# A change to a kernel

A Trainium2 kernel in Tile. Each change is traced through the code before it is run; then its result is given, and at the end why.

## The inputs

From the reference program:

~~~python
D_MODEL = 1024
BATCH = 1
SEQ = 1024
DEPTH = 1
DEC_BATCH = 8
DEC_SEQ = 4
PAST_LEN = 2048
PAGE_SIZE = 128
HEAD_DIM = 64
MIX_WIDTH = D_MODEL
ATT_WIDTH = MIX_WIDTH // 2
CONV_DIM = MIX_WIDTH - ATT_WIDTH
N_Q_HEADS = ATT_WIDTH // HEAD_DIM
N_KV_HEADS = 2
GQA_GROUP = N_Q_HEADS // N_KV_HEADS
CONV_GROUPS = CONV_DIM // HEAD_DIM
CONV_WIDTH = 3
WINDOW = 128
BLOCK = 128
N_BUCKETS = 32
MAX_DISTANCE = 128
D_FF = 2816
D_PLE = 256
RMS_EPS = 1e-6
IN_COLS = ATT_WIDTH + 2 * N_KV_HEADS * HEAD_DIM + 3 * CONV_DIM
NEG_INF = -1e30
kernel_name = "hybrid_swa_shortconv_macaron_decoder_step"
_drawn_inputs = setup_inputs
def setup_inputs(seed: int = 0) -> dict:
    key = jax.random.key(seed)
    ks = jax.random.split(key, 32)
    f32 = jnp.float32
    def nrm(k, shape, scale):
        return jax.random.normal(k, shape, f32) * scale
    def gain(k, shape):
        return 1.0 + 0.05 * jax.random.normal(k, shape, f32)
    win = min(WINDOW, PAST_LEN)
    D = D_MODEL
    return {
        "x_prompt": nrm(ks[0], (BATCH, SEQ, D), 1.0),
        "x_sample": nrm(ks[1], (DEC_BATCH, DEC_SEQ, D), 1.0),
        "p_prompt": nrm(ks[2], (DEPTH, BATCH, SEQ, D_PLE), 1.0),
        "p_sample": nrm(ks[3], (DEPTH, DEC_BATCH, DEC_SEQ, D_PLE), 1.0),
        "cache_k": nrm(ks[4], (DEPTH, DEC_BATCH, win, N_KV_HEADS, HEAD_DIM), 1.0),
        "cache_v": nrm(ks[5], (DEPTH, DEC_BATCH, win, N_KV_HEADS, HEAD_DIM), 1.0),
        "state_conv": nrm(ks[6], (DEPTH, DEC_BATCH, CONV_WIDTH - 1, CONV_DIM), 1.0),
        "rel_bias": nrm(ks[7], (N_BUCKETS, N_Q_HEADS), 0.5),
        "g_ffn1": gain(ks[8], (DEPTH, D)),
        "w1_gate": nrm(ks[9], (DEPTH, D, D_FF), D ** -0.5),
        "w1_up": nrm(ks[10], (DEPTH, D, D_FF), D ** -0.5),
        "w1_down": nrm(ks[11], (DEPTH, D_FF, D), D_FF ** -0.5),
        "g_mix": gain(ks[12], (DEPTH, D)),
        "w_in": nrm(ks[13], (DEPTH, D, IN_COLS), D ** -0.5),
        "q_norm": gain(ks[14], (DEPTH, HEAD_DIM)),
        "k_norm": gain(ks[15], (DEPTH, HEAD_DIM)),
        "sinks": nrm(ks[16], (DEPTH, N_Q_HEADS), 1.0),
        "w_conv": nrm(ks[17], (DEPTH, CONV_WIDTH, CONV_DIM), CONV_WIDTH ** -0.5),
        "w_out": nrm(ks[18], (DEPTH, MIX_WIDTH, D), MIX_WIDTH ** -0.5),
        "g_ffn2": gain(ks[19], (DEPTH, D)),
        "w2_gate": nrm(ks[20], (DEPTH, D, D_FF), D ** -0.5),
        "w2_up": nrm(ks[21], (DEPTH, D, D_FF), D ** -0.5),
        "w2_down": nrm(ks[22], (DEPTH, D_FF, D), D_FF ** -0.5),
        "g_ple": gain(ks[23], (DEPTH, D)),
        "w_ple_gate": nrm(ks[24], (DEPTH, D, D), D ** -0.5),
        "w_ple_proj": nrm(ks[25], (DEPTH, D_PLE, D), D_PLE ** -0.5),
    }
def setup_inputs(seed=0):
    import zlib
    import numpy as np
    out = dict(_drawn_inputs(seed))
    spreads = {}
    factors = {'q_norm': 8.0, 'sinks': 8.0, 'g_ffn2': 3.669, 'g_ple': 7.761}
    for name, (base, spread) in spreads.items():
        noise = np.random.default_rng([zlib.crc32(name.encode()), seed]).standard_normal(out[name].shape)
        drawn = base * np.exp(spread * noise) if base else spread * noise
        out[name] = __import__('jax').numpy.asarray(drawn.astype(out[name].dtype))
    for name, factor in factors.items():
        out[name] = (out[name] * factor).astype(out[name].dtype)
    return out
~~~

## The kernel

This version passes the check below. Parts that the changes do not touch are left out, as marked.

~~~python
from contextlib import ExitStack
import concourse.bass as bass
import concourse.tile as tile
from concourse import mybir
from concourse._compat import with_exitstack
F32 = mybir.dt.float32
F32R = mybir.dt.float32r
I32 = mybir.dt.int32
AF = mybir.ActivationFunctionType
ALU = mybir.AluOpType
AX = mybir.AxisListType
P = 128
D = 1024
KT = 8
# ... lines 15 to 79 left out
def tile_decoder_layer(
    ctx, tc, xT, peT, vecs, ident_d, table, onehot, w1gu, w1d, win, wout, w2gu, w2d, wpp, wpg,
    kcT, vc, stT, yT, kwpT, vwp, cvp, kwsT, vws, cvs,
):
# ... lines 84 to 88 left out
    dram = ctx.enter_context(tc.tile_pool(name="dram", bufs=1, space=bass.MemoryType.DRAM))
# ... lines 90 to 110 left out
        return (pool or mm).tile([P, 512], F32, name="ps", tag="ps")
# ... lines 112 to 114 left out
    flags = set()
    def after(d, fn):
        queue.append((now[0] + d, seq[0], fn))
        seq[0] += 1
# ... lines 119 to 121 left out
    def need(flag):
        while flag not in flags:
            run_first()
# ... lines 125 to 156 left out
    def wdone(i):
        assert i == st["done"], (i, st)
        parts.pop(i)
        st["done"] += 1
    def tick(split=True):
        now[0] += 1
        if split and can_split():
            split_one()
        while queue and min(queue)[0] <= now[0]:
            run_first()
# ... lines 167 to 172 left out
    UNIT = {}
# ... lines 174 to 213 left out
    def small_chain(ms, y, n):
        rsqrt_chain((ms, y, small.tile([P, n], F32, name="nt", tag=f"nt{n}", bufs=1 if n > 6 else 2)))
# ... lines 216 to 242 left out
    def norm_r(c, name, s):
        W = CW[c]
        r = small.tile([P, 3], F32, name="pr", tag=f"pr{c}", bufs=1)
        def sums():
# ... lines 247 to 255 left out
            small_chain(ms, r, 3)
# ... lines 257 to 270 left out
    def proj(u, c):
        wh, wl = wget(u)
        ps = psb()
        W = CW[c]
        pairs = [(wh[:, k * P:(k + 1) * P], wl[:, k * P:(k + 1) * P], xnh[c][k], xnl[c][k]) for k in KORD]
        mm_group(ps, W, pairs)
        return ps
# ... lines 278 to 380 left out
        sub, add = ALU.subtract, ALU.add
# ... lines 382 to 518 left out
    def n_stat(c):
# ... lines 520 to 534 left out
        small_chain(ms.rearrange("p h i -> p (h i)"), r.rearrange("p h i -> p (h i)"), 6)
# ... lines 536 to 679 left out
        def put(self, ps, up, h, first=False):
# ... lines 681 to 774 left out
    bs_d = dram.tile([P, 2, 132], F32, name="bs_d")
    def bias_table():
# ... lines 777 to 780 left out
        ps = psb(sm)
# ... lines 782 to 785 left out
        flat = tb_d.rearrange("h m -> (h m)")
        nc.gpsimd.dma_start(out=rep_d, in_=flat.unsqueeze(0).broadcast_to([P, PITCH]))
# ... lines 788 to 846 left out
    pe_split(qraw, qh, ql, s1)
    for m in range(4, 8):
        for c in range(2):
            pe_group(m, c)
    for k in range(KT):
        n_square(1, k)
    def chunk1_steps(g):
        return [lambda: n_stat(1)] + [lambda kp=kp, j=j: n_y(1, kp, g, j) for j in range(2) for kp in range(2)]
    def norm_hook(g, xm):
        def hook(r, ch):
            for m in (r, r + 4):
                if ch == 0:
                    prep(0, m, g)
            for c in ((0,), (1, 2))[ch]:
                for m in (r, r + 4):
                    square(c, m)
            if ch and xm:
                for m in (r, r + 4):
                    nc.sync.dma_start(out=xm_d[:, m], in_=X[m])
        return hook
    def first_units(U, name, g, evac):
        nst = [norm_r(c, name, 9) for c in range(3)]
        def preps(c, n):
            for k in KORD[4 * n:4 * n + 4]:
                prep(c, k, g)
        def group(u, c):
            ps = proj(U + u, c)
            if c == 2:
                wdone(U + u)
            tick(c == 2)
            return ps
        a = group(0, 0)
        nst[0][0]()
        split_next()
        b = group(1, 0)
        nst[0][1]()
        preps(1, 0)
        evac(0, 0, a)
        evac(1, 0, b)
        split_next()
        a = group(2, 0)
        preps(1, 1)
        nst[1][0]()
        evac(2, 0, a)
        a = group(3, 0)
        nst[1][1]()
        evac(3, 0, a)
        for u in range(4):
            a = group(u, 1)
            if u < 2:
                preps(2, u)
            if u in (1, 2):
                nst[2][u - 1]()
            evac(u, 1, a)
        for u in range(4):
            evac(u, 2, group(u, 2))
    dp = Down(w1d, xin, norm_hook(GM, True), 4)
    dp.run(gate_up(w1gu, G1, lw1, chunk1_steps(G1), dp))
    mix = [at("mix", MIXAT[c], KT * CW[c]).rearrange("p (k w) -> p k w", k=KT) for c in range(3)]
    U0 = UNIT["win"]
    ks = [slot(0, [P, 1056], F32R, "ks0"), slot(10, [P, 1056], F32R, "ks1")]
    kend = at("kend", 31520, 160)
    vtm = slot(1, [P, 8, P], F32, "vtm")
    vsm = at("vsm", 44864, P, rows=NS)
    bias = [slot(2 + kv, [P, 4, 256], F32, f"bias{kv}") for kv in range(2)]
    kct = slot(6, [P, 8, P], F32, "kct")
    vct = slot(8, [P, 8, P], F32, "vct")
    misc = at("misc", 31008, 512)
    bs = misc[:, 0:264].rearrange("p (k w) -> p k w", k=2)
    qs = misc[:, 264:392].rearrange("p (i t) -> p i t", t=NS)
    bn = misc[:, 392:456].rearrange("p (k b t) -> p k b t", k=2, t=4)
    sst = at("sst", 14592, 64).rearrange("p (i b s) -> p i b s", i=4, b=8)
    rep_f = rep_d.rearrange("q m -> (q m)")
    rows = rep_f[127:127 + 127 * (PITCH - 1)].rearrange("(q r) -> q r", r=PITCH - 1)
    lastrow = rep_f[127 + 127 * (PITCH - 1):]
    for h in range(8):
        o = h * TBL
        nc.gpsimd.dma_start(out=bias[h // 4][:127, h % 4], in_=rows[:, o:o + 256])
        nc.gpsimd.dma_start(out=bias[h // 4][127:128, h % 4], in_=lastrow[o:o + 256].unsqueeze(0))
        nc.gpsimd.dma_start(
            out=bs_d[(h % 4) * NS:(h % 4 + 1) * NS, h // 4].rearrange("(b t) k -> b t k", t=4),
# ... lines 928 to 938 stand in the diff
        kg = wtile("kg")
        sq = wtile("ksq")
        nc.vector.tensor_tensor(out=kg[:, :W], in0=ps[:, :W], in1=rbc("nm", c), op=ALU.mult)
        nc.scalar.activation(out=sq[:, :W], in_=kg[:, :W], func=AF.Square)
        def stat():
            p2 = psb(sm)
            ms = small.tile([P, 3, 2], F32, name="kms", tag="kms")
            r = small.tile([P, 3, 2], F32, name="kr", tag="kr")
            nc.vector.memset(ms, 1.0)
            for i, o, n in tiles_of(c):
                nc.tensor.matmul(p2[:n, 2 * i:2 * i + 2], lhsT=sq[:, o:o + n], rhs=bo, start=True, stop=True)
            nf = 3 if c < 2 else 2
            nc.vector.tensor_scalar(out=ms[:, :nf], in0=p2[:, :2 * nf].rearrange("p (i h) -> p i h", h=2), scalar1=1.0 / 64, scalar2=EPS, op0=ALU.mult, op1=ALU.add)
            if nf < 3:
                nc.vector.tensor_scalar(out=ms[:NS, 2], in0=p2[:NS, 4:6], scalar1=1.0 / 64, scalar2=EPS, op0=ALU.mult, op1=ALU.add)
            small_chain(ms.rearrange("p i h -> p (i h)"), r.rearrange("p i h -> p (i h)"), 6)
            def bc():
                p3 = psb(sm)
                for i, o, n in tiles_of(c):
                    for kv in range(2):
                        nc.tensor.matmul(p3[kv * 64:(kv + 1) * 64, o:o + n], lhsT=r[:n, i, kv:kv + 1].broadcast_to([n, 64]), rhs=ident[:n, :n], start=True, stop=True)
                nc.vector.scalar_tensor_tensor(out=kg[:, :W], in0=kg[:, :W], scalar=vec[:, GK:GK + 1], in1=p3[:, :W], op0=ALU.mult, op1=ALU.mult)
                sl = slice(CS[c], CS[c] + W)
                for kv in range(2):
                    own, other = HALF[kv], HALF[1 - kv]
                    nc.scalar.copy(out=ks[kv][own, sl], in_=kg[own, :W])
                    nc.vector.tensor_tensor(out=ks[kv][other, sl], in0=kg[own, :W], in1=ks[kv][own, sl].bitcast(F32), op=ALU.subtract)
                flags.add(("k", c))
                if c == 2:
                    nc.scalar.copy(out=kend, in_=kg[:, 128:288])
                    nc.sync.dma_start(out=kwpT, in_=kend[:, 0:P])
                    nc.sync.dma_start(out=kwsT[:, :, 124:128], in_=kend[:, P:].rearrange("p (b s) -> p b s", s=4))
            after(2, bc)
        after(2, stat)
    def v_evac(c, ps):
        W = CW[c]
        vT = wtile("vT")
        nc.vector.tensor_tensor(out=vT[:, :W], in0=ps[:, :W], in1=rbc("nm", c), op=ALU.mult)
        def tr():
            p2 = psb(sm)
            for i, o, n in tiles_of(c):
                nc.tensor.transpose(out=p2[:n, o:o + P], in_=vT[:, o:o + n], identity=ident)
            nf = 3 if c < 2 else 2
            nc.scalar.copy(out=vtm[:, 3 * c:3 * c + nf], in_=p2[:, :nf * P].rearrange("p (i d) -> p i d", d=P))
            flags.add(("v", c))
            if c == 2:
                nc.scalar.copy(out=vsm, in_=p2[:NS, 256:384])
                nc.sync.dma_start(out=vwp, in_=vtm[:, 7])
                for b in range(8):
                    nc.sync.dma_start(out=vws[b, 124:128], in_=vsm[4 * b:4 * b + 4])
        after(2, tr)
    msq = at("msq", 14656, 72).rearrange("p (t i h) -> p t i h", t=9, i=4)
    rq = at("rq", 14728, 72).rearrange("p (t i h) -> p t i h", t=9, i=4)
    nc.vector.memset(msq, 1.0)
    def q_evac(i, c, ps):
        W = CW[c]
        sq = wtile("qsq")
        z = wtile("qz")
        nc.vector.tensor_tensor(out=z[:, :W], in0=ps[:, :W], in1=rbc("nm", c), op=ALU.mult)
        nc.scalar.activation(out=sq[:, :W], in_=z[:, :W], func=AF.Square)
        nc.scalar.activation(out=mix[c][:, i], in_=z[:, :W], func=AF.Identity, scale=vec[:, GQ:GQ + 1])
        def stat():
            p2 = psb(sm)
            for t, o, n in tiles_of(c):
                nc.tensor.matmul(p2[:n, 2 * t:2 * t + 2], lhsT=sq[:, o:o + n], rhs=bo, start=True, stop=True)
            nf = 3 if c < 2 else 2
            nc.vector.tensor_scalar(out=msq[:, 3 * c:3 * c + nf, i], in0=p2[:, :2 * nf].rearrange("p (t h) -> p t h", h=2), scalar1=1.0 / 64, scalar2=EPS, op0=ALU.mult, op1=ALU.add)
# ... lines 1006 to 1016 stand in the diff
        for i in range(4):
            for kv in range(2):
                nc.tensor.matmul(p2[kv * 64:(kv + 1) * 64, i * NS:(i + 1) * NS], lhsT=rq[:NS, 8, i, kv:kv + 1].broadcast_to([NS, 64]), rhs=ident[:NS, :NS], start=True, stop=True)
        nc.vector.tensor_tensor(out=qs, in0=mix[2][:, 0:4, 256:288], in1=p2[:, :P].rearrange("p (i t) -> p i t", t=NS), op=ALU.mult)
        for kv in range(2):
            nc.vector.tensor_tensor(
                out=bn[:, kv], in0=bs[:, kv, 128:132].unsqueeze(1).broadcast_to([P, 8, 4]),
                in1=vec[:, BD:BD + 8].unsqueeze(2).broadcast_to([P, 8, 4]), op=ALU.add,
            )
        flags.add("qs")
    tasks = []
    def block_tasks(b):
        c, qo = b // 3, (b % 3) * P
        k0 = (b - 1) * P if b else 0
        kw = 256 if b else P
# ... lines 1032 to 1037 stand in the diff
            for kv in range(2):
                own, other = HALF[kv], HALF[1 - kv]
                q = mix[c][own, :, qo:qo + P][:, 0:4]
                nc.scalar.copy(out=qh[own, :, kv], in_=q)
                nc.scalar.copy(out=qh[other, :, kv], in_=q)
                nc.vector.tensor_tensor(out=ql[own], in0=q, in1=qh[own, :, kv].bitcast(F32), op=ALU.subtract)
        def scores(half):
            pss = [psb(sm), psb(sm)]
            qh, ql = cell["q"]
            keys = slice(k0, k0 + kw)
            for ii in range(2):
                i = 2 * half + ii
                for kv in range(2):
                    out = pss[kv][:, ii * 256:ii * 256 + kw]
                    nc.tensor.matmul(out, lhsT=qh[:, i, kv], rhs=ks[kv][:, keys], start=True, stop=False)
                for kv in range(2):
                    out = pss[kv][:, ii * 256:ii * 256 + kw]
                    nc.tensor.matmul(out, lhsT=ql[HALF[kv], i], rhs=ks[kv][HALF[kv], keys], start=False, stop=True)
            for kv in range(2):
                if half == 0:
                    S[kv] = slot(4 + kv, [P, 4, 256], F32, "S")
                s = S[kv]
                for ii in range(2):
                    i = 2 * half + ii
                    nc.vector.scalar_tensor_tensor(out=s[:, i, :kw], in0=pss[kv][:, ii * 256:ii * 256 + kw], scalar=rq[:, b, i, kv:kv + 1], in1=bias[kv][:, i, bo_:], op0=ALU.mult, op1=ALU.add)
                if half == 1:
                    softmax(kv)
        def softmax(kv):
            s = S[kv]
            mx = small.tile([P, 4], F32, name="mx", tag="mx")
            nc.vector.tensor_reduce(out=mx, in_=s[:, :, :kw], op=ALU.max, axis=AX.X)
            sk = vec[:, SK + 4 * kv:SK + 4 * kv + 4]
            nc.vector.tensor_tensor(out=mx, in0=mx, in1=sk, op=ALU.max)
            dm = small.tile([P, 4], F32, name="dm", tag="dm")
            nm = small.tile([P, 4], F32, name="nm", tag="nm")
            den = small.tile([P, 4], F32, name="den", tag="den")
            nc.vector.tensor_tensor(out=dm, in0=sk, in1=mx, op=ALU.subtract)
            nc.vector.tensor_scalar(out=nm, in0=mx, scalar1=-1.0, scalar2=None, op0=ALU.mult)
            nc.scalar.activation(out=dm, in_=dm, func=AF.Exp)
            for i in range(4):
                nc.scalar.activation(out=s[:, i, :kw], in_=s[:, i, :kw], func=AF.Exp, bias=nm[:, i:i + 1], accum_out=den[:, i:i + 1])
            nc.vector.tensor_tensor(out=den, in0=den, in1=dm, op=ALU.add)
            nc.vector.reciprocal(out=den, in_=den)
            nc.gpsimd.tensor_tensor(out=s[:, :, :kw], in0=s[:, :, :kw], in1=den.unsqueeze(2).broadcast_to([P, 4, kw]), op=ALU.mult)
        def trans(kv):
            pt = slot(6 + kv, [P, 2, 512], F32, "PT")
            PT[kv] = pt
            for kt in range(kw // P):
                ps = psb(sm)
                for i in range(4):
                    nc.tensor.transpose(out=ps[:, i * P:(i + 1) * P], in_=S[kv][:, i, kt * P:(kt + 1) * P], identity=ident)
                (nc.scalar.copy if kt else nc.vector.tensor_copy)(out=pt[:, kt], in_=ps)
        def av():
            ps = psb(sm)
            nk = kw // P
            for kt in range(nk):
                for kv in range(2):
                    r_ = slice(kv * 64, kv * 64 + 64)
                    nc.tensor.matmul(ps[r_], lhsT=vtm[:, (b - 1 if b else 0) + kt, r_], rhs=PT[kv][:, kt], start=(kt == 0), stop=(kt == nk - 1))
            nc.scalar.copy(out=mix[c][:, 0:4, qo:qo + P], in_=ps.rearrange("p (i q) -> p i q", q=P))
            flags.add(("att", b))
        return [(0, split), (1, lambda: scores(0)), (2, lambda: scores(1)), (3, lambda: trans(0)), (4, lambda: trans(1)), (7, av)]
    def sample_tasks():
        S, PT = [None, None], [None, None]
        def scores(kv):
            need("qs")
            r_ = slice(kv * 64, kv * 64 + 64)
            s = slot(4 + kv, [P, 8, 132], F32, "Ss")
            S[kv] = s
            lhs = qs[r_].rearrange("p i t -> p (i t)")
            for half in range(2):
                ps = psb(sm)
                nc.tensor.matmul(ps, lhsT=lhs, rhs=kct[r_, 4 * half:4 * half + 4].rearrange("p b w -> p (b w)"), start=True, stop=True)
                for b in range(4 * half, 4 * half + 4):
                    nc.vector.scalar_tensor_tensor(out=s[:, b, :P], in0=ps[:, (b % 4) * P:(b % 4 + 1) * P], scalar=vec[:, BD + b:BD + b + 1], in1=bs[:, kv, :P], op0=ALU.add, op1=ALU.add)
            ps = psb(sm)
            nc.tensor.matmul(ps[:, :NS], lhsT=lhs, rhs=kend[r_, P:], start=True, stop=True)
            nc.vector.tensor_tensor(out=s[:, :, P:], in0=ps[:, :NS].rearrange("p (b t) -> p b t", t=4), in1=bn[:, kv], op=ALU.add)
            mx = small.tile([P, 1], F32, name="smx", tag="smx")
            dm = small.tile([P, 1], F32, name="sdm", tag="sdm")
            nm = small.tile([P, 1], F32, name="snm", tag="snm")
            den = small.tile([P, 1], F32, name="sden", tag="sden")
            sf = s.rearrange("p b k -> p (b k)")
            sk = vec[:, SKS + kv:SKS + kv + 1]
            nc.vector.tensor_reduce(out=mx, in_=sf, op=ALU.max, axis=AX.X)
            nc.vector.tensor_tensor(out=mx, in0=mx, in1=sk, op=ALU.max)
            nc.vector.tensor_tensor(out=dm, in0=sk, in1=mx, op=ALU.subtract)
            nc.vector.tensor_scalar(out=nm, in0=mx, scalar1=-1.0, scalar2=None, op0=ALU.mult)
            nc.scalar.activation(out=dm, in_=dm, func=AF.Exp)
            nc.scalar.activation(out=sf, in_=sf, func=AF.Exp, bias=nm, accum_out=den)
            nc.vector.tensor_tensor(out=den, in0=den, in1=dm, op=ALU.add)
            nc.vector.reciprocal(out=den, in_=den)
            nc.vector.tensor_scalar(out=sf, in0=sf, scalar1=den, scalar2=None, op0=ALU.mult)
        def trans(kv):
            pt = slot(6 + kv, [P, 8, P], F32, "PTs")
            ptn = wtile("ptn", shape=[NS, P])
            PT[kv] = (pt, ptn)
            for half in range(2):
                ps = psb(sm)
                for b in range(4):
                    nc.tensor.transpose(out=ps[:, b * P:(b + 1) * P], in_=S[kv][:, 4 * half + b, :P], identity=ident)
                (nc.scalar.copy if half else nc.vector.tensor_copy)(out=pt[:, 4 * half:4 * half + 4], in_=ps.rearrange("p (b q) -> p b q", q=P))
            new = wtile("pnew", shape=[P, 8, 4])
            nc.vector.tensor_copy(out=new, in_=S[kv][:, :, P:])
            ps = psb(sm)
            nc.tensor.transpose(out=ps[:NS, :P], in_=new.rearrange("p b t -> p (b t)"), identity=ident)
            nc.vector.tensor_copy(out=ptn, in_=ps[:NS, :P])
        def av():
            ps = psb(sm)
            both = [slice(kv * 64, kv * 64 + 64) for kv in range(2)]
            for b in range(8):
                for kv, r_ in enumerate(both):
                    nc.tensor.matmul(ps[r_, :P], lhsT=vct[:, b, r_], rhs=PT[kv][0][:, b], start=(b == 0), stop=False)
            for kv, r_ in enumerate(both):
# ... lines 1152 to 1158 stand in the diff
    def kvq_evac(u, c, ps):
        if u == 0:
            k_evac(c, ps)
        elif u == 1:
            v_evac(c, ps)
        else:
            q_evac(u - 2, c, ps)
# ... lines 1166 to 1190 stand in the diff
        hnow[0] += 1
        while att and att[0][0] <= hnow[0]:
            att.pop(0)[2]()
    def proj2(u, c):
        wh, wl = wget(u)
        ps = psb()
        W = CW[c]
        for k in range(KT):
            ks = slice(k * P, (k + 1) * P)
            nc.tensor.matmul(ps[:, :W], lhsT=wh[:, ks], rhs=xnh[c][k], start=(k == 0), stop=False)
            nc.tensor.matmul(ps[:, :W], lhsT=wl[:, ks], rhs=xnh[c][k], start=False, stop=False)
            nc.tensor.matmul(ps[:, :W], lhsT=wh[:, ks], rhs=xnl[c][k], start=False, stop=(k == KT - 1))
# ... lines 1203 to 1208 stand in the diff
        def one(k0):
            for k in range(k0, k0 + 2):
                nc.scalar.copy(out=xnh[c][k], in_=mix[c][:, k])
                nc.vector.tensor_tensor(out=xnl[c][k], in0=mix[c][:, k], in1=xnh[c][k].bitcast(F32), op=ALU.subtract)
            if k0 + 2 < KT:
                after(1, lambda: one(k0 + 2))
            else:
                flags.add(("mx", c))
        def begin():
            for b in [3 * c, 3 * c + 1, 3 * c + 2]:
                while ("att", b) not in flags:
                    att.pop(0)[2]()
            one(0)
        after(1, begin)
    ucol = at("ucol", 35776, 72).rearrange("p (i n) -> p i n", i=4)
    for i in range(4):
        uc, uh, ub = (U0 + 6 + 3 * i + n for n in range(3))
        w = [vec[:, WC + 3 * i + n:WC + 3 * i + n + 1] for n in range(3)]
        carry = None
        for c in range(3):
            W = CW[c]
            ps = proj2(uc, c)
            if c == 2:
                wdone(uc)
            cg = wtile("cg")
            rb = rbc("nm", c)
            nc.vector.tensor_tensor(out=cg[:, :W], in0=ps[:, :W], in1=rb, op=ALU.mult)
            nc.gpsimd.tensor_tensor(out=cg[:, :W], in0=cg[:, :W], in1=rb, op=ALU.mult)
            tick(); half()
            ps = proj2(uh, c)
            if c == 2:
                wdone(uh)
            u = wtile("u")
            y = wtile("cy")
            n = min(W, SEQ - CS[c])
            if c == 0:
                nc.gpsimd.memset(u[:, 0:2], 0.0)
            else:
                nc.gpsimd.tensor_copy(out=u[:, 0:2], in_=carry[:, 384:386])
            nc.vector.tensor_tensor(out=u[:, 2:2 + n], in0=ps[:, :n], in1=cg[:, :n], op=ALU.mult)
            nc.vector.tensor_scalar(out=y[:, :n], in0=u[:, 0:n], scalar1=w[0], scalar2=None, op0=ALU.mult)
            nc.vector.scalar_tensor_tensor(out=y[:, :n], in0=u[:, 1:1 + n], scalar=w[1], in1=y[:, :n], op0=ALU.mult, op1=ALU.add)
            nc.vector.scalar_tensor_tensor(out=y[:, :n], in0=u[:, 2:2 + n], scalar=w[2], in1=y[:, :n], op0=ALU.mult, op1=ALU.add)
            if c == 2:
                us = small.tile([P, 8, 6], F32, name="us", tag="us", bufs=1)
                ys = y[:, n:W].rearrange("p (b t) -> p b t", t=4)
                nc.gpsimd.tensor_copy(out=us[:, :, 0:2], in_=sst[:, i])
                nc.vector.tensor_tensor(out=us[:, :, 2:6], in0=ps[:, n:W].rearrange("p (b t) -> p b t", t=4), in1=cg[:, n:W].rearrange("p (b t) -> p b t", t=4), op=ALU.mult)
                nc.vector.tensor_scalar(out=ys, in0=us[:, :, 0:4], scalar1=w[0], scalar2=None, op0=ALU.mult)
                nc.vector.scalar_tensor_tensor(out=ys, in0=us[:, :, 1:5], scalar=w[1], in1=ys, op0=ALU.mult, op1=ALU.add)
                nc.vector.scalar_tensor_tensor(out=ys, in0=us[:, :, 2:6], scalar=w[2], in1=ys, op0=ALU.mult, op1=ALU.add)
                nc.gpsimd.tensor_copy(out=ucol[:, i, 0:2], in_=u[:, n:n + 2])
                nc.gpsimd.tensor_copy(out=ucol[:, i, 2:18].rearrange("p (b s) -> p b s", s=2), in_=us[:, :, 4:6])
            nc.gpsimd.tensor_tensor(out=y[:, :W], in0=y[:, :W], in1=rb, op=ALU.mult)
            carry = u
            tick(); half()
            ps = proj2(ub, c)
            if c == 2:
                wdone(ub)
            nc.vector.tensor_tensor(out=mix[c][:, 4 + i], in0=y[:, :W], in1=ps[:, :W], op=ALU.mult)
            tick(); half()
            if i == 3:
                split_mix(c)
    nc.sync.dma_start(out=cvp, in_=ucol[:, :, 0:2])
    nc.sync.dma_start(out=cvs, in_=ucol[:, :, 2:18])
    def load_xm(ks):
        for k in ks:
            nc.sync.dma_start(out=X[k], in_=xm_d[:, k])
    UO = UNIT["wout"]
    def out_group(m, c):
        need(("mx", c))
        ps = proj(UO + m, c)
        x = X[m][:, cols(c)]
        nc.vector.tensor_tensor(out=x, in0=x, in1=ps[:, :CW[c]], op=ALU.add)
    need(("mx", 0))
    need(("mx", 1))
    load_xm(range(5))
    steps0 = chunk0_steps(G2)
    lw2 = None
    order = [(m, c) for m0 in (0, 4) for c in (0, 1) for m in range(m0, m0 + 4)] + [(m, 2) for m in range(KT)]
    for m, c in order:
# ... lines 1290 to 1294 left out
        if c == 2:
            wdone(UO + m)
        tick()
# ... lines 1298 to 1316 left out
    def ple_gate(m, c):
        pgate[m, c] = proj(UG + m, c)
        tick()
# ... lines 1320 to 1342 left out
    for m in range(4, 8):
        if m + 2 < 8:
            ple_proj(m + 2)
        for c in range(3):
            ple_gate(m, c)
            if c == 2:
                wdone(UG + m)
# ... lines 1350 to 1364 left out
def kernel(**inputs):
# ... lines 1366 to 1401 left out
    order = [w[:, 512:640], w[:, 640:768], *heads]
    for i in range(4):
        order += [w[:, o + i * P:o + (i + 1) * P] for o in (1280, 1792, 768)]
    arrays["win"] = _cols(np.concatenate(order, axis=1))
# ... lines 1406 to 1412 left out
    arrays["kcT"] = a["cache_k"][0].reshape(NB, P, P).transpose(2, 0, 1).reshape(P, NB * P)
    arrays["vc"] = a["cache_v"][0].reshape(NB, P, P).transpose(1, 0, 2).reshape(P, NB * P)
# ... lines 1415 to 1423 left out
    yT, kwpT, vwp, cvp, kwsT, vws, cvs = (np.asarray(res[f"out_{i}_dram"]) for i in range(len(outs)))
    y = yT.reshape(P, KT, NT).transpose(2, 1, 0).reshape(NT, D)
    return (
# ... lines 1427 to 1431 left out
        np.ascontiguousarray(kwsT.transpose(1, 2, 0).reshape(1, NB, P, 2, 64)),
        vws.reshape(1, NB, P, 2, 64),
        np.ascontiguousarray(cvs.reshape(P, 4, NB, 2).transpose(2, 3, 1, 0).reshape(1, NB, 2, 512)),
    )
~~~

## The check

Each version is built for the chip and then run in the instruction-level simulator with its race detector on. The run must end, and the outputs must be finite and agree with the reference within bounds. A version can fail by a data race, a semaphore race, a deadlock, NaN or inf, wrong values, a read of memory that it has not written, or a refusal by the build. The simulator fills memory that was never written with NaN and refuses most reads of bytes that still belong to an earlier tile. Tile gives a tile its slot at its first write; tiles of one tag take their slots in the order in which the code first writes them, while other ready work may be reordered; a deadlock over slots is found when the kernel is built.

## Change 1, to the kernel above

~~~diff
--- before.py
+++ after.py
@@ -928,11 +928,12 @@
             in_=rows[0:4, o:o + 132].unsqueeze(0).broadcast_to([8, 4, 132]),
         )
     nc.gpsimd.dma_start(out=bs, in_=bs_d)
-    nc.gpsimd.dma_start(out=kct, in_=kcT.rearrange("p (b w) -> p b w", b=8))
-    nc.gpsimd.dma_start(out=vct, in_=vc.rearrange("p (b w) -> p b w", b=8))
     nc.sync.dma_start(out=sst, in_=stT.rearrange("p (i b s) -> p i b s", i=4, b=8))
-    nc.sync.dma_start(out=kwsT[:, :, 0:124], in_=kct[:, :, 4:128])
-    nc.sync.dma_start(out=vws.rearrange("b w c -> w b c")[0:124], in_=vct[4:128])
+    def cache_load():
+        nc.sync.dma_start(out=kct, in_=kcT.rearrange("p (b w) -> p b w", b=8))
+        nc.sync.dma_start(out=vct, in_=vc.rearrange("p (b w) -> p b w", b=8))
+        nc.sync.dma_start(out=kwsT[:, :, 0:124], in_=kct[:, :, 4:128])
+        nc.sync.dma_start(out=vws.rearrange("b w c -> w b c")[0:124], in_=vct[4:128])
     bo = vec[:, BO:BO + 2]
     def k_evac(c, ps):
         W = CW[c]
@@ -1006,11 +1007,13 @@
             if nf < 3:
                 nc.vector.tensor_scalar(out=msq[:NS, 8, i], in0=p2[:NS, 4:6], scalar1=1.0 / 64, scalar2=EPS, op0=ALU.mult, op1=ALU.add)
             flags.add(("q", i, c))
-            if i == 3 and c == 2:
-                rqf = rq.rearrange("p t i h -> p (t i h)")
-                small_chain(msq.rearrange("p t i h -> p (t i h)"), rqf, 72)
-                nc.vector.tensor_scalar(out=rqf, in0=rqf, scalar1=0.125, scalar2=None, op0=ALU.mult)
-                after(1, q_sample)
+            if i == 3:
+                flat = lambda t: t[:, 3 * c:3 * c + 3].rearrange("p t i h -> p (t i h)")
+                small_chain(flat(msq), flat(rq), 24)
+                nc.vector.tensor_scalar(out=flat(rq), in0=flat(rq), scalar1=0.125, scalar2=None, op0=ALU.mult)
+                flags.add(("rq", c))
+                if c == 2:
+                    after(1, q_sample)
         after(2, stat)
     def q_sample():
         p2 = psb(sm)
@@ -1032,6 +1035,7 @@
         bo_ = 256 - kw
         S, PT, cell = [None, None], [None, None], {}
         def split():
+            need(("rq", c))
             qh = slot(8, [P, 4, 2, P], F32R, "qh")
             ql = at("ql", 31008, 512, F32R).rearrange("p (i q) -> p i q", i=4)
             cell["q"] = qh, ql
@@ -1152,7 +1156,7 @@
                 nc.tensor.matmul(ps[r_, :P], lhsT=vsm[:, r_], rhs=PT[kv][1], start=False, stop=True)
             nc.scalar.copy(out=mix[2][:, 0:4, 256:288], in_=ps[:, :P].rearrange("p (i t) -> p i t", t=NS))
             flags.add(("att", 8))
-        return [(0, lambda: scores(0)), (1, lambda: scores(1)), (5, lambda: trans(0)), (6, lambda: trans(1)), (8, av)]
+        return [(0, cache_load), (3, lambda: scores(0)), (4, lambda: scores(1)), (8, lambda: trans(0)), (9, lambda: trans(1)), (11, av)]
     def later(lst, t0):
         for d, fn in lst:
             after(t0 + d, fn)
@@ -1166,25 +1170,15 @@
         if u == 1 and c == 1:
             st["end"] = 26
     first_units(U0, "nm", GM, kvq_evac)
-    for i in range(2, 4):
-        for c in range(3):
-            ps = proj(U0 + 2 + i, c)
-            q_evac(i, c, ps)
-            tick()
-        wdone(U0 + 2 + i)
     in_order(False)
-    t0 = 3
-    order = ["s", 0, 1, 2, 3, 4, 5, 6, 7]
-    PERIOD = 3
-    sched = t0
-    half_after = []
+    order = [0, 1, 2, 3, 4, "s", 5, 6, 7]
     att = []
     h0 = 2
     for b in order:
         lst = sample_tasks() if b == "s" else block_tasks(b)
         for d, fn in lst:
             att.append((h0 + d, len(att), fn))
-        h0 += 4 if b != "s" else 9
+        h0 += 4 if b != "s" else 12
     att.sort(key=lambda a: a[:2])
     hnow = [0]
     def half():
@@ -1203,6 +1197,15 @@
             if k == 3:
                 half()
         return ps
+    for c in range(3):
+        for i in range(2, 4):
+            ps = proj2(U0 + 2 + i, c) if c else proj(U0 + 2 + i, c)
+            if c == 2:
+                wdone(U0 + 2 + i)
+            q_evac(i, c, ps)
+            tick(c == 2)
+            if c:
+                half()
     def split_mix(c):
         W = CW[c]
         xn_tiles(c)
~~~

### Trace

1. The diff, hunk by hunk.
 - Loads of `kct` (slot 6) and `vct` (slot 8), with the two cache-out DMAs, move from gpsimd/sync into `cache_load` on sync. `bs` stays loaded up front.
 - `q_evac` computes `rq` per chunk (24 columns, tag `nt24`) and adds the flag `("rq", c)`. `q_sample` is still queued after chunk 2.
 - `split` gains `need(("rq", c))`.
 - The sample task list becomes `cache_load` at 0, scores at 3 and 4, trans at 8 and 9, av at 11.
 - The old q loop for i = 2, 3 goes. The order becomes `[0, 1, 2, 3, 4, "s", 5, 6, 7]`, and "s" takes 12 halves.
 - A new q loop, chunk-outer, uses `proj` for c = 0 and `proj2` otherwise, and calls `half()`.

2. The schedule, by hand from `h0 = 2`. Block 0 runs its split at 2, scores at 3 and 4, trans at 5 and 6, av at 9. Block 1 splits at 6, block 2 at 10, block 3 at 14, block 4 at 18 (trans at 21 and 22, av at 25). "s" has `h0` = 22: cache_load 22, scores 25 and 26, trans 30 and 31, av 33. Block 5 splits at 34, block 6 at 38, block 7 at 42 with av at 49. Ties are broken by `len(att)`, so block 4's trans(1) comes before `cache_load` at 22, and block 4's av before sample scores(0) at 25.

3. Does `cache_load` at 22 destroy block 4's data? Slot 8 held block 4's `qh`, last read in scores(1) at 20, so `vct` follows it. Slot 6 holds `PT[0]` of block 4, which `av` at 25 still reads, while `kct` is slot 6 and is written at 22. In traced order `cache_load` at 22 precedes the read by block 4's `av` at 25. What happens depends on how `slot` is built, in lines left out. With separate tiles the load simply waits for the release after av, since that av needs nothing from `kct`. With plain views of one arena, the later av would read cache keys in place of probabilities: a wrong value. This stays open and counts toward a failure in the view case.

4. Slots 6 and 8 after the load: scores(0) and scores(1) read `kct` at 25 and 26, and `PTs` takes slot 6 at 30. `vct` is read by av at 33, and block 5's `qh` takes slot 8 at 34. The two cache-out DMAs read `kct[:, :, 4:128]` and `vct[4:128]` right after the loads, with Tile making their waits. Nothing is lost on this side.

5. What other buffers did the old sample-first order protect? `misc = at("misc", 31008, 512)` holds `bs` in columns 0:264, `qs` in 264:392 and `bn` in 392:456. `split` makes `ql = at("ql", 31008, 512, F32R)`: the same offset and the same length, confirmed by `kend` starting at 31520 = 31008 + 512. Formerly "s" ran first, so `misc` was dead before any `ql` was written. Now five blocks write `ql` before the sample tasks.

6. Following `misc`. `nc.gpsimd.dma_start(out=bs, in_=bs_d)` remains ahead of everything. At half 2, block 0's split writes all 512 columns: `nc.vector.tensor_tensor(out=ql[own], in0=q, ...)` covers `own` = `HALF[0]` and `HALF[1]`, hence all 128 partitions. So `bs` is gone. No line reloads it: `cache_load` brings in only `kct` and `vct`.

7. `qs` and `bn`: chunk 0 of the new loop has no `half()`; chunks 1 and 2 have up to two per `proj2` iteration, so about eight halves pass before the loop ends. `q_sample` is queued after chunk 2's stat, about there. It computes `bn` from `bs[:, kv, 128:132]`, already query residuals, and writes `qs`. Blocks 2, 3 and 4 split at 10, 14 and 18 and cover columns 264:456 again. At 25 sample scores(0) calls `need("qs")`; the flag is set, but `lhs = qs[r_]` and `bs[:, kv, :P]` address bytes last filled by block 4's `ql`.

8. How would this show? If `at` gives views of one arena, which its offsets in columns suggest, ordering is tracked and the sample reads finite residuals: wrong queries and wrong bias, with any masking in the table lost. Outputs for the 32 sample tokens then come out finite and far off. If each `at` call is a tile with its own lifetime, `ql` of block 0 waits for the release of `misc`, which waits for the sample scores, which wait for slot 6 behind block 4's `PT`: a cycle through blocks 0 to 4. The definition of `at` is left out, so the split between these two rests on the column offsets only.

9. The per-chunk statistics. `flat(msq)` takes tiles 3c to 3c+2, 3·4·2 = 24 columns, contiguous in the `(t i h)` layout, with c = 2 ending at tile 8. Every i = 0..3 for chunk c is queued before i = 3's stat, and queue order by time keeps it last. `nc.vector.memset(msq, 1.0)` covers the unused rows of tile 8. `nt24` has n > 6, so bufs = 1; the three uses in turn are harmless.

10. `need(("rq", c))`: block 0 at half 2 falls after `q_evac(3, 0, ps)` has queued its stat; block 3 at half 14 and "s" at 25 come after the loop. `need` can always run the queued stat.

11. `proj2` in the new q loop: it accumulates eight k times three matmuls with one `start` at k = 0 and one `stop`, in one bank from `psb()`. It is defined above the loop, and `wdone` is called for U0+4 then U0+5, as its assert asks. Whether both units stay resident rests on left-out lines of `wget`. HWDGE DMAs for the caches have no cast or accumulate, so sync may issue them.

12. Ranking: the reuse of columns 31008 to 31519 is met on every schedule, because no line places the sample reads ahead of block 0's split. The slot 6 overlap at half 22 points the same way in the view case. Finite wrong values are the leading forecast; a slot deadlock at build is the main alternative.

Verdict before the run: it gives wrong values (chance of passing: 4 in 100).

### Result

The version read memory that it had not written, or went out of bounds.

~~~text
RuntimeError: Attempt to read data for sbuf tensor misc_a31008_9078 (id: 406) accessed memory that's potentially conflicting with
  - ql_a31008_9887 (line 98, id: 496)
~~~

## Trying a fix

Steps 5 to 7 hold: `misc_a31008_9078` is the tile read, `ql_a31008_9887` the conflicting one. `misc` must be filled between block 4's scores and block 5's split, needing no extra space. Step 3's slot 6 overlap is the same slip; `cache_load` must follow block 4's `av`.

~~~diff
--- before.py
+++ after.py
@@ -928,11 +928,13 @@
             in_=rows[0:4, o:o + 132].unsqueeze(0).broadcast_to([8, 4, 132]),
         )
-    nc.gpsimd.dma_start(out=bs, in_=bs_d)
     nc.sync.dma_start(out=sst, in_=stT.rearrange("p (i b s) -> p i b s", i=4, b=8))
     def cache_load():
+        nc.sync.dma_start(out=bs, in_=bs_d)
         nc.sync.dma_start(out=kct, in_=kcT.rearrange("p (b w) -> p b w", b=8))
         nc.sync.dma_start(out=vct, in_=vc.rearrange("p (b w) -> p b w", b=8))
         nc.sync.dma_start(out=kwsT[:, :, 0:124], in_=kct[:, :, 4:128])
         nc.sync.dma_start(out=vws.rearrange("b w c -> w b c")[0:124], in_=vct[4:128])
+        need(("rq", 2))
+        q_sample()
     bo = vec[:, BO:BO + 2]
     def k_evac(c, ps):
@@ -1013,6 +1015,4 @@
                 nc.vector.tensor_scalar(out=flat(rq), in0=flat(rq), scalar1=0.125, scalar2=None, op0=ALU.mult)
                 flags.add(("rq", c))
-                if c == 2:
-                    after(1, q_sample)
         after(2, stat)
     def q_sample():
@@ -1157,5 +1157,5 @@
             nc.scalar.copy(out=mix[2][:, 0:4, 256:288], in_=ps[:, :P].rearrange("p (i t) -> p i t", t=NS))
             flags.add(("att", 8))
-        return [(0, cache_load), (3, lambda: scores(0)), (4, lambda: scores(1)), (8, lambda: trans(0)), (9, lambda: trans(1)), (11, av)]
+        return [(3, cache_load), (4, lambda: scores(0)), (5, lambda: scores(1)), (8, lambda: trans(0)), (9, lambda: trans(1)), (11, av)]
     def later(lst, t0):
         for d, fn in lst:
~~~

`misc` is first written at half 25, after block 4's last `ql` read at 20, and last read at 27, before block 5's split at 34. At 25 block 4's `av` precedes `cache_load` by list order, so slot 6 is free too. No space is added. The risk is that `at` or `slot`, left out, ties lifetime to the call instead of the first write, or that weight residency in the new q loop hides a fault. Chance of passing: 77 in 100.

The patched version passed the check.

The run confirms that the fault is cured (the patched version was not run on a chip). The patch gives up the up-front `bs` load, the early `q_sample`, and two of three halves between `cache_load` and the scores. Moving `cache_load` behind block 4's `av` was not tested alone. "Steps 5 to 7 hold" is too broad: step 7 puts block 2's split after `q_sample`, but it comes before.

## Why change 1 failed

The deciding rule is the check's own: most reads of bytes that still belong to an earlier tile are refused, and this one was.

Before the change "s" came first: sample scores at halves 2 and 3, block 0's split only at 11, so every read of `misc` came before the first `ql`.

A chip would be harmed (not run): no line reloads `bs`, so the sample scores would use query residuals as bias.

The trace in hindsight. Steps 5 and 6 found the cause. Step 8 went wrong, and step 12's ranking and the verdict's wrong values with it: step 8 weighed only arena views (wrong values) and a slot deadlock. It never tried the third outcome, which the check states: a refused read. Each `at` call carries a name and an offset, and each `slot` call a name, a shape and a dtype, which hinted at separate tiles.

Step 7 lists block 2's split among those after `q_sample`. By the printed ticks, `q_sample` runs on the third tick after the last `q_evac`, while block 2 splits at half 10, just after the second. Three splits, each writing `ql`, precede it.

Step 3's second suspicion has the order right: `cache_load` at 22 writes `kct` in slot 6 while block 4's `av` at 25 still reads `PT[0]`. Its claim that separate tiles would simply wait was not run, and the order is the one that was refused for `misc`: a read traced after another tile's write on its bytes. The patched version lacks this overlap, since its `cache_load` comes after that `av`, both at half 25.

To carry over. When a task is moved behind others that reuse a fixed address, list each tile at that address with its first write and last read in the new order, and, where another tile is written in between, move one-time loads such as `bs` along with their readers or give them bytes of their own. If a read then falls after another named tile's write, consider refusal by the checker before wrong values.
